# A change to a kernel

A Trainium2 kernel in raw Bass. Each change is traced through the code before it is run; then its result is given, and at the end why.

## The inputs

From the reference program:

~~~python
D_MODEL = 1024
BATCH = 1
SEQ = 1024
DEPTH = 2
DEC_BATCH = 1
DEC_SEQ = 32
PAST_LEN = 512
CHUNK = 64
N_EVEN = (DEPTH + 1) // 2
N_ODD = DEPTH // 2
SSM_WIDTH = D_MODEL // 2
SSM_GROUP = 16
SSM_GROUPS = SSM_WIDTH // SSM_GROUP
SSM_STATE = 64
DT_MIN = 1e-3
DT_MAX = 1e-1
HEAD_DIM = 64
N_HEADS = (D_MODEL // 2) // HEAD_DIM
N_KV_HEADS = 2
GQ = N_HEADS // N_KV_HEADS
WINDOW = 128
WINDOW_CHUNKS = WINDOW // CHUNK
ROPE_THETA = 10000.0
EVEN_IN = SSM_WIDTH + (N_HEADS + 2 * N_KV_HEADS) * HEAD_DIM
CONV_WIDTH = 3
N_MEM = 256
X_HEADS = 4
X_HEAD_DIM = D_MODEL // X_HEADS
D_FF = 2816
EPS = 1e-6
NEG = -1e30
kernel_name = 'hybrid_s5_swa_shortconv_stream_step'
F32 = jnp.float32
~~~

The reference program's inputs, by name, type and shape:

~~~text
x_prompt: float32 [1, 1024, 1024]
x_sample: float32 [1, 32, 1024]
mem_prompt: float32 [1, 256, 1024]
cache_win_k: float32 [1, 1, 128, 2, 64]
cache_win_v: float32 [1, 1, 128, 2, 64]
state_ssm_re: float32 [1, 1, 32, 64]
state_ssm_im: float32 [1, 1, 32, 64]
state_conv_mix: float32 [1, 1, 2, 1024]
state_conv_ffn: float32 [2, 1, 2, 2816]
cache_mem_k: float32 [2, 1, 256, 4, 256]
cache_mem_v: float32 [2, 1, 256, 4, 256]
norm_mix: float32 [2, 1024]
norm_xattn: float32 [2, 1024]
norm_ffn: float32 [2, 1024]
norm_final: float32 [1024]
w_in_even: float32 [1, 1024, 1280]
w_out_even: float32 [1, 1024, 1024]
ssm_a_re: float32 [1, 32, 64]
ssm_a_im: float32 [1, 32, 64]
ssm_log_dt: float32 [1, 32, 64]
ssm_b_re: float32 [1, 32, 64, 16]
ssm_b_im: float32 [1, 32, 64, 16]
ssm_c_re: float32 [1, 32, 16, 64]
ssm_c_im: float32 [1, 32, 16, 64]
ssm_d: float32 [1, 32, 16]
w_glu: float32 [1, 512, 512]
attn_sinks: float32 [1, 8]
w_in_odd: float32 [1, 1024, 3072]
conv_mix_w: float32 [1, 3, 1024]
w_out_odd: float32 [1, 1024, 1024]
xattn_wq: float32 [2, 1024, 1024]
xattn_wkv: float32 [2, 1024, 2048]
xattn_wo: float32 [2, 1024, 1024]
ffn_w_up: float32 [2, 1024, 5632]
ffn_conv_w: float32 [2, 3, 2816]
ffn_w_down: float32 [2, 2816, 1024]
~~~

## The kernel

This version passes the check below. Parts that the changes do not touch are left out, as marked.

~~~python
from contextlib import ExitStack
import numpy as np
import concourse.bass as bass
from concourse import mybir
F32, F32R, I32 = mybir.dt.float32, mybir.dt.float32r, mybir.dt.int32
ALU = mybir.AluOpType
ACT = mybir.ActivationFunctionType
AX = mybir.AxisListType
P = 128
D, KT = 1024, 8
SEQ, DEC = 1024, 32
NCH, CW = 3, 352
TW = NCH * CW
# ... lines 14 to 16 left out
HEADS = 4
CK, NCK = 8, SEQ // 8
CC = NCK + 1 + DEC // CK
NEG = -1e30
BLK = 1024
VALUE_BANKS = ((4, 5), (0, 3))
# ... lines 23 to 29 stand in the diff
_n = _t = 0
for _name, _b, _tl in PHASES:
    N0[_name], T0[_name] = _n, _t
    _n, _t = _n + _b, _t + _tl
STREAM, NBLOCKS = _n, _n + 2 * PAIRED + PAIRED_C + KV_LATER
NEXT = {a[0]: b[0] for a, b in zip(PHASES, PHASES[1:])}
COLS = {}
_c = 0
for _name, _w in [("g_mix0", 8), ("g_x0", 8), ("g_f0", 8), ("g_mix1", 8), ("g_x1", 8), ("g_f1", 8), ("g_fin", 8),
                  ("cm_w", 24), ("cm_s", 16), ("cf_w0", 66), ("cf_s0", 44), ("cf_w1", 66), ("cf_s1", 44),
                  ("sink", 8), ("a_re", 16), ("a_im", 16), ("log_dt", 16), ("h0_re", 16), ("h0_im", 16)]:
    COLS[_name] = (_c, _w)
# ... lines 42 to 48 stand in the diff
D_SLOTS = {"g": (3, 2, 1, 0), "v": (0, 1, 2, 3)}
BANKS = {"g": dict(b1=0, b2=1, x0=2, x1=3, b3=4, b4=5), "v": dict(b1=6, b3=7, b2=0, x0=1, x1=2, b4=3)}
MIXER_PAIRS = ("0B", "1C", "1V", "1B", "2C", "2V", "2B", "3C", "3V", "3B")
MIXER_SLOTS = {x: "gv"[j % 2] for j, x in enumerate(MIXER_PAIRS)}
MIXER_BANKS = {x: "g" if x[1] == "C" else "v" for x in MIXER_PAIRS}
PRODUCTS = ("P1", "P5", "P6", "X0", "P7", "P2", "X1", "P3", "P4")
class Steps:
    def __init__(self, sem, names, before=0, start=0):
        self.sem, self.n = sem, len(names)
        self.k = {x: start + before * len(names) + i + 1 for i, x in enumerate(names)}
    def at(self, name, i=0):
        return self.sem, i * self.n + self.k[name]
GAIN = {"inp": "g_mix0", "x0": "g_x0", "f0": "g_f0", "c1": "g_mix1", "x1": "g_x1", "f1": "g_f1", "fin": "g_fin"}
QSLOT = {"k": 0, "q0": 1, "q1": 0, "q2": 1, "q3": 0}
ADDS = {"out": 32, "x0": 32, "f0": 88, "c1": 32, "x1": 32, "f1": 88}
# ... lines 64 to 69 left out
def build(nc, a):
    with ExitStack() as ctx:
# ... lines 72 to 81 left out
            def put(name, shape, dt=F32):
                t = place(name, shape, dt, offset=pos[0])
                pos[0] += (4 * int(np.prod(shape[1:])) + 31) // 32 * 32
                assert pos[0] <= limit, (name, pos[0] - limit)
                return t
# ... lines 87 to 89 left out
        X = place("X", [P, KT, TW])
# ... lines 91 to 104 left out
        LNV = place("LNV", [P, TW])
# ... lines 106 to 112 left out
        put = region(arena, end)
# ... lines 114 to 121 left out
        put = region(16512, xh_off)
# ... lines 123 to 128 left out
        q_off = arena + 4 * 4 * CK * CC
        put = region(q_off, q_off + 4 * 4 * TW)
# ... lines 131 to 135 left out
        put = region(end - 4128, end)
        CR, CI = put("CR", [P, 16, 16]), put("CI", [P, 16, 16])
        DD = place("DD", [16, 512], offset=end - 4128)
        AS = put("AS", [P, 17, 16])
        ASI = put("ASI", [P, 16], I32)
        AR = put("AR", [P, 16, 9])
        put = region(16512, xh_off)
        later = [put(f"WK{x}", [P, BLK]) for x in range(2, 6)]
        MR2 = put("MR2", [P, KT, NMEM])
        WK = [put(f"WK{x}", [P, BLK]) for x in range(2)] + later
        put = region(arena, end)
        UJ = put("UJ", [P, 4, CK, CC])
        Q = put("Q", [P, 4, TW])
        KB = put("KB", [P, 1408])
        VB = put("VB", [P, 11, P])
# ... lines 151 to 156 stand in the diff
        put("QS", [P, 4, P])
        put("OS", [P, 512])
        put = region(hh_off, hh_end)
        COS, SIN = put("COS", [P, TW]), put("SIN", [P, TW])
        QR = put("QR", [P, 2, TW])
        UG = place("UG", [P, 32, CC], offset=arena)
        SB = place("SB", [P, 2, 8, 256], offset=wh_off)
        PT = place("PT", [P, 8, 2, P], offset=rstd_off)
        put = region(xh_off, x_end)
# ... lines 166 to 170 left out
        TMR = place("TMR", [P, CK, 512], offset=hh_off)
        put = region(hh_off, hh_end)
        S1, S2 = put("S1", [P, 16, NCK + DEC // CK]), put("S2", [P, 16, NCK + DEC // CK])
        GY = place("GY", [P, 4, TW], offset=hh_off)
        put = region(arena + 4 * 4 * CK * CC, end)
        GH, GL = put("GH", [P, 4, TW], F32R), put("GL", [P, 4, TW], F32R)
        put = region(arena, end)
# ... lines 178 to 186 left out
        put = region(arena + 46 * 1024, end)
        C2, RSTD2 = put("C2", [P, TW]), put("RSTD2", [P, TW])
        put = region(arena, end)
# ... lines 190 to 194 left out
        RA, ST = put("RA", [P, BLK]), put("ST", [P, 512])
        PS = ctx.enter_context(nc.psum_tensor("PS", [P, 8, 512], F32))
        def pset(s):
            return PS[:, 3 * s:3 * s + 3, 0:CW]
# ... lines 199 to 202 left out
        def raw_of(x, op):
            first, second = (WR[:, 0, :], WR[:, 1, :]) if x == "g" else (LNV[:, 0:BLK], RA[:])
            return {"A11": first[:, 0:512], "A12": first[:, 512:], "A21": second[:, 0:512], "A22": second[:, 512:], "S1": ST[:], "S2": ST[:],
                    "S3": first[:, 0:512], "S4": first[:, 512:]}[op]
        def down_raw(h, x="v"):
            return ((WR[:, 0, :], WR[:, 1, :]) if x == "g" else (LNV[:, 0:BLK], RA[:]))[h // 2].rearrange("p (k c) -> p k c", k=2)[:, :, (h % 2) * 256:(h % 2) * 256 + 256]
        def as_down(x):
            return x.rearrange("p (k c) -> p k c", k=2)
        def early_t4(k):
            return LNV[:, k * CW:(k + 1) * CW] if k < 3 else RA[:, 0:CW]
# ... lines 213 to 227 left out
        def last_square(c, o):
            return chunk(SQ[:, o // NCH, :], o % NCH) if o < 6 else chunk((C2, RSTD2)[c % 2], o - 6)
        def token_chunk(x, c):
            return chunk(x, (2, 1, 0)[c])
        def tiled(x):
            return x.rearrange("p (c w) -> p c w", c=NCH)
        def chunk(x, c):
            return x[:, c * CW:(c + 1) * CW]
# ... lines 236 to 239 left out
        tile_done = sem("tile_done")
# ... lines 241 to 245 left out
        par_vec, par_pe, par_act = (sem("par_" + x) for x in ("vec", "pe", "act"))
        c_ld, b_ld, d_ld = sem("par_c_load"), sem("par_b_load"), sem("par_d_load")
        zero_out, rot_out, cm_out, tm_out = sem("zeros_out"), sem("rotations_out"), sem("cm_out"), sem("tm_out")
# ... lines 249 to 251 left out
        NORMS = ["inp", "x0", "f0", "c1", "x1", "f1", "fin"]
        n_act, n_sum, n_lo, n_tot, n_rs = {}, {}, {}, {}, {}
        for q in NORMS:
            n_act[q] = Steps(sem(f"norm_{q}_act"), [s + str(m) for m in range(KT) for s in ({"inp": ["sq", "hi"], "fin": ["sq"]}.get(q, ["sq", "hi"]))])
            if q == "fin":
                n_act[q] = Steps(n_act[q].sem, [f"sq{j}" for j in range(NCH * KT)])
            n_sum[q] = sem(f"norm_{q}_sum")
            n_lo[q] = sem(f"norm_{q}_lo")
            n_tot[q] = sem(f"norm_{q}_total")
            n_rs[q] = sem(f"norm_{q}_rstd")
        add = {q: sem(f"add_{q}") for q in ADDS}
# ... lines 263 to 269 stand in the diff
                names += [x]
            elif x != "VT":
                names += [x]
        ivec = Steps(sem("inp_vec"), names)
        iact = Steps(sem("inp_act"), [x + s for x in INP for s in {"u": "PS", "V": "ab"}.get(x[0], "")])
        zeroed, tm_made = sem("mixer_zeroed"), sem("tm_made")
        mix_ld, uj_out, ug_in = sem("mix_loads"), sem("u_to_dram"), sem("u_by_group")
# ... lines 277 to 296 left out
        for l in (0, 1):
# ... lines 298 to 310 left out
            xp[l] = Steps(sem(f"x{l}_pe"), skew([("S", 0), ("T", 2)], 11, {4: "Vs", 8: "Va"}, "Vb") + ["Vc"])
# ... lines 312 to 314 left out
            xe[l] = Steps(sem(f"x{l}_queries"), [f"e{j}" for j in range(2 * NCH)])
# ... lines 316 to 365 left out
        for g in range(4):
# ... lines 367 to 369 left out
            else:
                early = ["C" + x for x in ("U2", "x0p", "x0", "U3", "C22", "r22", "C11", "x1p", "x1", "C12", "r12", "C21", "r21")]
                early += ["cqp0", "cqs0", "cqp1", "cqs1"]
                early += ["V" + x for x in ("U2", "x0p", "x0", "U3", "C22", "m22", "C11", "x1p", "x1", "C12", "m12")] + ["w0", "st0", "a0", "VC21", "Vm21", "b0", "c0"]
# ... lines 374 to 389 left out
        st_out = {q: sem(f"{q}_state_out") for q in ("f0", "c1", "f1")}
        outs = sem("outputs")
        fin, last_tile = sem("fin_y"), sem("last_tiles")
        mark = {"R": 60, "H": 62, "S": 66, "inp": KT - 1}
        block = ctx.enter_context(nc.Block())
        @block.vector
        def _(dv):
# ... lines 397 to 431 left out
            R = [AS[:, k, :] for k in range(17)]
# ... lines 433 to 450 left out
            dt, rho, th, cs, sn, k, r, z, p, sg = R[0:10]
# ... lines 452 to 477 left out
            def norm_lo(q, m):
                dv.wait_ge(*n_act[q].at(f"hi{m}"))
                dv.scalar_tensor_tensor(out=XL[:, m, :], in0=(XR if q == "inp" else X)[:, m, :], scalar=col(GAIN[q], m), in1=XH[:, m, :].bitcast(F32),
                                        op0=ALU.mult, op1=ALU.subtract).then_inc(n_lo[q], 1)
            def last_adds(ph, first_tile, nxt):
                for m in range(KT + 1):
                    if m < KT:
                        dv.wait_ge(tile_done, first_tile + m)
                        dv.wait_ge(add[ph], ADDS[ph] - 2 * KT + m + 1)
                        dv.tensor_tensor(tiled(X[:, m, :]), tiled(X[:, m, :]), pset(m % 2), ALU.add).then_inc(add[ph], 1)
# ... lines 488 to 493 left out
            for n in range(low[0] - 1, N0["inp"]):
                if n >= low[0]:
                    kv_low(n)
                while split < KT and NORM_AT[split] + 4 <= n:
                    norm_lo("inp", split)
                    split += 1
            assert split == KT
            low[0] = N0["inp"]
            do_sum = chain(n_sum["inp"])
# ... lines 503 to 505 left out
            assert mark["inp"] == do_sum.count[0]
# ... lines 507 to 519 left out
            def first_powers():
# ... lines 521 to 530 left out
                for i in range(3):
                    o = (ERP[:, :, 1], EIP[:, :, 1]) if i == 2 else (cs, sn)
                    cmul(*o, cs, sn, cs, sn, *R[12:16])
# ... lines 534 to 554 left out
            def input_weights():
                lr, li = col("a_re", 0, 16), col("a_im", 0, 16)
                nr, den, d2, fr, fi, q1, q2 = R[10:17]
# ... lines 558 to 563 left out
                do(dv.tensor_tensor(q1, nr, lr, ALU.mult))
                do(dv.tensor_tensor(q2, ai, li, ALU.mult))
                do(dv.tensor_tensor(fr, q1, q2, ALU.add))
                do(dv.tensor_tensor(fr, fr, den, ALU.mult))
                do(dv.tensor_tensor(q1, ai, lr, ALU.mult))
                do(dv.tensor_tensor(q2, nr, li, ALU.mult))
                do(dv.tensor_tensor(fi, q1, q2, ALU.subtract))
# ... lines 571 to 588 left out
                do(dv.tensor_tensor(PI[:], pw(AR, 0), ch(BBI), ALU.mult))
                do(dv.tensor_tensor(T3[:], pw(AI, 0), ch(BBR), ALU.mult))
                mark["P"] = do(dv.tensor_tensor(PI[:], PI[:], T3[:], ALU.add))
            def impulse_rows():
                dv.wait_ge(par_kr, 1)
                do(dv.tensor_copy(KR[:], PS[:, 6, :]))
# ... lines 595 to 611 stand in the diff
                    if x in ("q2", "q3"):
                        dv.wait_ge(*ivec.at({"q2": "rot_q0", "q3": "rot_q1"}[x]))
                    dv.tensor_tensor(tiled(QR[:, QSLOT[x], :]), ps, tiled(RSTD[:]), ALU.mult).then_inc(ivec.sem, 1)
                elif x == "v":
                    dv.tensor_tensor(tiled(VTT[:]), ps, tiled(RSTD[:]), ALU.mult).then_inc(ivec.sem, 1)
                elif x[0] == "u":
                    t = int(x[1])
                    zero(dv.memset(UJ[:, t, :, NCK:NCK + 1], 0.0))
                    if t:
                        dv.wait_ge(*iact.at(f"u{t - 1}S"))
                    dv.tensor_tensor(tiled(LNV[:]), ps, tiled(RSTD[:]), ALU.mult).then_inc(ivec.sem, 1)
                elif x[0] == "R":
# ... lines 624 to 632 stand in the diff
                        dv.tensor_tensor(KB[:, 1280:1312], LNV[:, S0:TW], qr[:, S0:TW], ALU.add).then_inc(ivec.sem, 1)
                    else:
                        dv.tensor_tensor(dst, dst, qr, ALU.add).then_inc(ivec.sem, 1)
                if x == "u0":
                    rotations((1, 2, 4, 8, 16, 32))
                elif x == "u1":
                    mark["E"] = rotations((64,))
                    zero_pads()
                elif x == "u2":
                    input_weights()
                elif x == "u3":
                    powers_re()
                elif x == "Rk":
                    powers_im()
                elif x == "q0":
                    readout_re()
                elif x == "q1":
                    readout_im()
                elif x == "Rq0":
                    impulse_rows()
            def att(k, s, nq=P, kind=1, values=True, scores=True, between=None):
# ... lines 654 to 667 left out
                if scores:
# ... lines 669 to 671 left out
                    dv.tensor_reduce(SMX[0:nq, s, 0:8], SB[0:nq, s], AX.X, ALU.max).then_inc(aa_vec.sem, 1)
# ... lines 673 to 693 left out
            dv.tensor_copy(TM[:].rearrange("p g (j h) -> p j g h", j=CK), TMR[:].rearrange("p j (g h) -> p j g h", g=32)).then_inc(tm_made, 1)
            def scans(t0):
                dv.wait_ge(ssm_rot, 12 + 6 * (t0 // 4))
                for lo, w, init in ((1, NCK, None), (NCK + 2, DEC // CK, ("h0_re", "h0_im"))):
# ... lines 698 to 709 left out
            for j in range(4):
                h, l = (HH, HL) if j < 2 else (XH, XL)
                dv.wait_ge(*glu_act.at(f"bh{j}"))
                dv.tensor_tensor(l[:, j, :], Q[:, j, :], h[:, j, :].bitcast(F32), ALU.subtract).then_inc(glu_vec.sem, 1)
            def out_add(c, tile):
                m = c % KT
                dv.wait_ge(tile_done, tile)
                if c >= KT:
                    dv.wait_ge(add["out"], c - KT + 1)
                dv.tensor_tensor(tiled(X[:, m, :]), tiled(X[:, m, :]), pset(m % 2), ALU.add).then_inc(add["out"], 1)
            dv.wait_ge(x_back, 16 * KT)
            for c in range(16):
                out_add(c, T0["outb"] + c + 1)
# ... lines 723 to 726 left out
            for j in range(4):
                dv.wait_ge(*glu_act.at(f"sig{j}"))
                dv.wait_ge(*glu_vec.at(f"gl{j}"))
                dv.tensor_tensor(GY[:, j, :], GY[:, j, :], LNV[:], ALU.mult).then_inc(glu_vec.sem, 1)
                dv.wait_ge(*glu_act.at(f"hi{j}"))
                dv.tensor_tensor(XL[:, 4 + j, :], GY[:, j, :], XH[:, 4 + j, :].bitcast(F32), ALU.subtract).then_inc(glu_vec.sem, 1)
            for c in range(16, 24):
                out_add(c, T0["outa"] + c - 15)
            last_adds("out", T0["outa"] + 9, "x0")
            def cross(l, prev, nxt):
                q, v, ac, te = f"x{l}", xv[l], xa[l], xp[l]
                t0 = T0[q]
                def take(i, j, bank, tile):
                    if j % NCH == 2:
                        dv.wait_ge(tile_done, tile)
                    elif not (isinstance(i, int) and i == 0):
                        dv.wait_ge(xc[l], i * 4 + ((0, 1, 0, 2, 3)[j] - 3))
                    dv.scalar_tensor_tensor(out=chunk(XQ[:, j // NCH, :], j % NCH), in0=PS[:, bank, 0:CW], scalar=1.0 / 16, in1=chunk(RSTD, j % NCH),
# ... lines 745 to 755 left out
                def attend(i, more=True):
                    tile = i * 10 + (t0 + 3)
                    for k in range(12):
                        t = k
                        if t < 9:
# ... lines 761 to 764 left out
                            dv.tensor_reduce(NX[0:nq, t % 3, 1:2], PS[0:nq, t % 2, 0:NMEM], AX.X, ALU.max, negate=True).then_inc(v.sem, 1)
# ... lines 766 to 794 left out
                def round_(i):
                    attend(i)
                    for m in range(KT):
# ... lines 798 to 802 left out
                        dv.wait_ge(tile_done, i * 10 + (t0 + 5 + m))
                        if not (isinstance(i, int) and i == 0):
                            dv.wait_ge(add[q], i * 8 + (m - 7))
                        dv.tensor_tensor(tiled(X[:, m, :]), tiled(X[:, m, :]), pset(m % 2), ALU.add).then_inc(add[q], 1)
                dv.wait_ge(tile_done, t0 + 1)
                dv.wait_ge(n_rs[q], 6)
                for j in range(NCH):
                    take(0, j, j, t0 + 1)
                def take_second(x, c):
                    dv.wait_ge(*{"s": (xq[l], 1), "a": (xq[l], 2), "b": (tile_done, t0 + 2)}[x])
# ... lines 813 to 848 left out
            def ffn(l, nxt):
# ... lines 850 to 861 left out
                def gate(e, tile):
                    dv.wait_ge(tile_done, tile)
                    if e == 0:
                        dv.wait_ge(n_rs[q], 6)
                    dv.tensor_tensor(tiled(GF[:, e, 2:TW + 2]), pset(0), tiled(RSTD[:]), ALU.mult).then_inc(v0.sem, 1)
# ... lines 867 to 870 left out
                def hid(e, tile):
                    dv.wait_ge(tile_done, tile)
                    dv.wait_ge(*v0.at(f"sm{e}"))
                    dv.tensor_tensor(tiled(TAPF[:, e, 0:TW]), pset(1), tiled(TAPF[:, e, 0:TW]), ALU.mult).then_inc(v0.sem, 1)
                def last_token_sum():
                    dv.wait_ge(*past(ft_lo[l], 3))
                    for k in range(4):
                        dv.scalar_tensor_tensor(out=early_t4(k), in0=chunk(X[:, k + 4, :], 0), scalar=col(GAIN[q], k + 4), in1=TR[:, 1, k, :],
# ... lines 879 to 894 left out
                def group(g, last=False):
# ... lines 896 to 918 left out
                    def down_add(m):
# ... lines 920 to 922 left out
                        dv.tensor_tensor(tiled(X[:, m, :]), tiled(X[:, m, :]), pset(m % 2), ALU.add).then_inc(add[q], 1)
# ... lines 924 to 966 left out
            def final():
                def scale(c, o):
                    if o == 0:
                        dv.wait_ge(n_rs["fin"], 2 * c + 2)
                    x = token_chunk(X[:, o, :], c)
                    dv.scalar_tensor_tensor(out=x, in0=x, scalar=col("g_fin", o), in1=chunk(RSTD, c), op0=ALU.mult, op1=ALU.mult).then_inc(fin, 1)
                for j in range(NCH * KT):
# ... lines 974 to 977 left out
                    x = token_chunk(X[:, o, :], c)
# ... lines 979 to 981 left out
                dv.wait_ge(add["f1"], 80 + NCH * KT)
# ... lines 983 to 985 left out
            def conv(nxt):
# ... lines 987 to 1005 left out
                def plain(e):
                    dv.wait_ge(tile_done, t0 + 2 * e + 1)
                    if e == 0:
                        dv.wait_ge(n_rs[q], 6)
                    op(tiled(GF[:, e, 2:TW + 2]), pset(0), tiled(RSTD[:]), ALU.mult)
                    op(samples(e), PS[:, 2, CW - DEC:CW], RSTD[:, S0:TW], ALU.mult, v.at(f"0ccp{e}"))
                    again(0, e, v.at(f"0ccs{e}"))
                    dv.wait_ge(tile_done, t0 + 2 * e + 2)
# ... lines 1014 to 1018 left out
                def last_token_sum():
                    dv.wait_ge(*past(ft_lo["c"], 3))
                    for k in range(4):
                        dv.scalar_tensor_tensor(out=early_t4(k), in0=chunk(X[:, k + 4, :], 0), scalar=col(GAIN[q], k + 4), in1=TR[:, 1, k, :],
# ... lines 1023 to 1025 left out
                def first_pair(g):
# ... lines 1027 to 1029 left out
                    op(GF[:, 0, 2 + 2 * CW:2 + SEQ], b["x0"][:, 0:SEQ - 2 * CW], RSTD[:, 2 * CW:SEQ], ALU.mult, te.at(x + "X0"))
                    op(samples(0), b["x0"][:, CW - DEC:CW], RSTD[:, S0:TW], ALU.mult)
# ... lines 1032 to 1041 left out
                def down_add(g, m):
# ... lines 1043 to 1045 left out
                    dv.tensor_tensor(tiled(X[:, m, :]), tiled(X[:, m, :]), pset(m % 2), ALU.add).then_inc(add[q], 1)
                def second_pair(g):
# ... lines 1048 to 1050 left out
                    op(GF[:, 0, 2 + 2 * CW:2 + SEQ], b["x0"][:, 0:SEQ - 2 * CW], GF[:, 0, 2 + 2 * CW:2 + SEQ], ALU.mult, te.at(x + "X0"), v.at(f"{g}cqs1"))
                    op(samples(0), b["x0"][:, CW - DEC:CW], samples(0), ALU.mult)
# ... lines 1053 to 1073 left out
                def third_pair(g, filled):
# ... lines 1075 to 1092 left out
                    op(tapc(0, 2), b["x0"], tapc(0, 2), ALU.mult, te.at(x + "X0"), v.at(f"{g}sm0"))
# ... lines 1094 to 1128 left out
            cross(0, "out", "f0")
# ... lines 1130 to 1135 left out
        def _(pe):
# ... lines 1137 to 1140 left out
            def tile_a(n, s, pset_i, kt=KT, lhs=None, H=XH, L=XL, wait_lo=True, split=None, rest=None):
                if wait_lo:
                    pe.wait_ge(w_lo, n + 1)
                for k in range(kt):
# ... lines 1145 to 1147 left out
                    for c in range(NCH):
# ... lines 1149 to 1152 left out
                mm.then_inc(tile_done, 1)
            def block_b(n, s, marks, H=HH, L=HL, k0=0):
                pe.wait_ge(w_lo, n + 1)
                for o in range(4):
# ... lines 1157 to 1159 left out
                    for k in range(2):
                        wh, wl = lhs(k)
                        for c in range(NCH):
                            mm = mms(PS[:, 3 * (o % 2) + c, 0:CW], wh, wl, chunk(H[:, k0 + k, :], c), chunk(L[:, k0 + k, :], c),
                                     k == 0, k == 1)
                    mm.then_inc(tile_done, 1)
# ... lines 1166 to 1191 left out
            def quad(part, q, first=False):
                for s in range(4):
# ... lines 1194 to 1210 left out
                                mm = mms(PS[:, VALUE_BANKS[s // 2][mt], 0:256], MH[:, k, o], ML[:, k, o], h[:, w], l[:, w],
                                         k == 0, k == KT - 1)
                    mm.then_inc(tile_done, 1)
            quad(0, 0, True)
            quad(0, 1)
            quad(1, 2)
# ... lines 1217 to 1228 stand in the diff
                    pe.wait_ge(*ivec.at("v"))
                    for t in range(9):
# ... lines 1231 to 1243 stand in the diff
                    n += 1
                    if j == 0:
                        norm_total("inp", (0, 1))
            def read_out(g):
                t, o = g // 2, PS[:, g % 8, 0:CC]
                pe.matmul(o, TM[:, g, :], UG[:, g, :], start=True, stop=False)
# ... lines 1250 to 1267 left out
            def att(k, s, nq=P, values=True, scores=True, vb=None, pair=None):
                j, z, nj = k - 1, 1 - s, P if scores else DEC
                if scores:
                    if k:
                        pe.wait_ge(*aa_vec.at("s3", j))
                    else:
                        pe.wait_ge(*ivec.at("rot_q3"))
                        pe.wait_ge(zeroed, mark["Z"])
                        pe.wait_ge(mix_ld, 96)
                    cols = slice(S0, TW) if nq < P else slice(k * P, k * P + P)
                    keys = slice(1152, 1408) if nq < P else slice(k * P, k * P + 256)
                    for a in range(2):
                        for i in range(2):
                            for g in range(2):
                                r = slice(64 * g, 64 * g + 64)
                                mm = pe.matmul(PS[0:nq, 2 * a + g, 256 * i:256 * i + 256], Q[r, 2 * a + i, cols], KB[r, keys],
# ... lines 1284 to 1299 left out
                if k == 1:
                    pe.wait_ge(*iact.at("VTb"))
# ... lines 1302 to 1332 left out
            for x in ("sin_q2", "sin_q3"):
                pe.wait_ge(*ivec.at(x))
# ... lines 1335 to 1359 left out
            n = N0["outb"]
# ... lines 1361 to 1364 left out
            n = N0["glu"]
# ... lines 1366 to 1376 left out
            n = N0["outa"]
# ... lines 1378 to 1381 left out
            def down_tile(s, o, ps, ready=None):
                for k in range(2):
# ... lines 1384 to 1386 left out
                    for c in range(NCH):
                        mm = mms(PS[:, 3 * ps + c, 0:CW], WH[:, s, w], WL[:, s, w], chunk(HH[:, k, :], c), chunk(HL[:, k, :], c),
                                 k == 0, k == 1)
                mm.then_inc(tile_done, 1)
            def cross(l):
# ... lines 1392 to 1401 left out
                def half_chunk(i, h):
# ... lines 1403 to 1407 left out
                    for k in range(4 * (h % 2), 4 * (h % 2) + 4):
                        w = slice(k * P, (k + 1) * P)
                        mm = mms(PS[:, 6 + j % 2, 0:CW], WH[:, s, w], WL[:, s, w], chunk(XH[:, k, :], j % NCH), chunk(XL[:, k, :], j % NCH),
                                 k == 0, k == KT - 1)
                    if h % 2:
                        mm.then_inc(tile_done if j % NCH == 2 else xc[l], 1)
# ... lines 1414 to 1467 left out
                def first_output(nb, c):
# ... lines 1469 to 1473 left out
                    if c == 2:
                        mm.then_inc(tile_done, 1)
                def queries(nb):
# ... lines 1477 to 1482 left out
                    for x, c in ORDER:
# ... lines 1484 to 1488 left out
                        mm.then_inc(tile_done if x == "b" else xq[l], 1)
# ... lines 1490 to 1512 left out
            def a_tile(n, s, ps, free, wait_x=None, rest=None):
                pe.wait_ge(w_lo, n + 1)
                pe.wait_ge(*free)
                tile_a(0, s, ps, wait_lo=False, split=wait_x, rest=rest)
# ... lines 1517 to 1611 left out
            def tail_down(nb, q, base, first, second, bank, third, fourth):
# ... lines 1613 to 1631 left out
                piece(0, 1, 0, False).then_inc(tile_done, 1)
                piece(1, 1, 0, False).then_inc(tile_done, 1)
# ... lines 1634 to 1673 left out
            def conv():
                q, n, v, ac, te, lo = "c1", N0["c1"], cv, ca, fp["c"], flo["c"]
                a_tile(n, 0, 0, (add["f0"], 87), wait_x=q)
                a_tile(n + 1, 1, 1, (add["f0"], 88), rest=q)
# ... lines 1678 to 1700 left out
                def pair(x, free):
                    def at(name):
                        if name in free:
                            pe.wait_ge(*free[name])
                        if x == "0B" and name in ("P5", "P6", "P7", "P4"):
                            pe.wait_ge(*past(ft_lo["c"], {"P5": 4, "P6": 5, "P7": 6, "P4": 8}[name]))
# ... lines 1707 to 1755 left out
        def _(sp):
# ... lines 1757 to 1772 left out
            for s in (0, 1):
                sp.wait_ge(w_lo, N0["inp"] - 3 + s)
                sp.dma_start(WR[:, s, :], a["w"][N0["inp"] + KV_LATER + s]).then_inc(w_raw[s], 16)
# ... lines 1776 to 1786 left out
            def ffn_stream(l, skipped):
# ... lines 1788 to 1794 left out
                def group(g, more):
# ... lines 1796 to 1800 left out
                    sp.dma_start(LNV[:, 0:BLK], block(g, 1)).then_inc(raw[2][0], 16)
# ... lines 1802 to 1807 left out
                    sp.dma_start(LNV[:, 0:BLK], block(g, 3)).then_inc(raw[2][0], 16)
# ... lines 1809 to 1862 left out
            sp.wait_ge(tile_done, T0["outb"])
            for t, nm in ((ER, "er"), (EI, "ei")):
                sp.dma_start(t[:], a[nm]).then_inc(ssm_ld, 16)
            sp.wait_ge(*ivec.at("rot_q3"))
            sp.wait_ge(tm_out, 16 * CK)
# ... lines 1868 to 1877 left out
            sp.wait_ge(ssm_rot, mark["R"])
            sp.dma_start(CM[1][:].rearrange("p g m -> p (g m)"), a["cm"][:, 1]).then_inc(cm_ld, 16)
            sp.wait_ge(k2_done, 8)
            for m in range(KT):
                sp.dma_start(X[:, m, :], a["x"][:, m, :]).then_inc(x_back, 16)
# ... lines 1883 to 1886 left out
            sp.wait_ge(y_out, 16 * CK)
# ... lines 1888 to 1893 left out
            for c, o0, o1 in [(c, o, o + 4) for c in range(NCH) for o in (0, 4)]:
                sp.wait_ge(fin, KT * c + o1)
                w = slice((2 - c) * CW, (3 - c) * CW)
                sp.dma_start(a["y"][:, o0:o1, w], X[:, o0:o1, w]).then_inc(outs, 16)
            sp.wait_ge(outs, 16 * 2 * NCH)
        @block.gpsimd
        def _(pool):
# ... lines 1901 to 1918 left out
            pool.wait_ge(w_lo, N0["inp"])
# ... lines 1920 to 1953 left out
            for k, (h, c) in enumerate(((HR, NCK), (HI, NCK), (HR, CC), (HI, CC))):
# ... lines 1955 to 1971 left out
            def ffn_blocks(l):
# ... lines 1973 to 2037 left out
                for k0, k1 in ((0, 3), (3, 4)):
                    src = LNV[:].rearrange("p (k c) -> p k c", k=3) if k0 == 0 else RA[:, 0:CW].unsqueeze(1)
                    pool.tensor_tensor(XL[:, k0:k1, CW:2 * CW], src, XH[:, k0:k1, CW:2 * CW].bitcast(F32), ALU.subtract).then_inc(ft_lo[l][0], 1)
# ... lines 2041 to 2046 left out
            def mixer_blocks():
# ... lines 2048 to 2098 left out
                for k0, k1 in ((0, 3), (3, 4)):
                    src = LNV[:].rearrange("p (k c) -> p k c", k=3) if k0 == 0 else RA[:, 0:CW].unsqueeze(1)
                    pool.tensor_tensor(XL[:, k0:k1, CW:2 * CW], src, XH[:, k0:k1, CW:2 * CW].bitcast(F32), ALU.subtract).then_inc(ft_lo["c"][0], 1)
# ... lines 2102 to 2112 left out
            def last_sums():
                for c in range(NCH):
# ... lines 2115 to 2119 left out
            for ph, nxt in (("out", "x0"), ("x0", "f0"), ("f0", "c1"), ("c1", "x1"), ("x1", "f1"), ("f1", "fin")):
# ... lines 2121 to 2123 left out
                elif ph[0] == "f":
                    ffn_blocks(int(ph[1]))
                elif ph == "c1":
# ... lines 2127 to 2140 left out
        def _(act):
            def hi_block(n, s):
                act.wait_ge(w_raw[s], (n - s) * 8 + (16 - 8 * N0["inp"]))
                act.activation(WH[:, s, :], WR[:, s, :], ACT.Copy).then_inc(w_hi, 1)
            def step(n, s, tiles):
                act.wait_ge(tile_done, tiles)
                hi_block(n + 2, s)
            def norm_tile(q, m, x_final):
                act.wait_ge(*x_final)
                if q == "inp":
# ... lines 2151 to 2153 left out
                if q != "inp":
                    if m >= 2:
                        act.wait_ge(n_sum[q], m - 1)
                    act.activation(SQ[:, m % 2, :], X[:, m, :], ACT.Square).then_inc(n_act[q].sem, 1)
                if q != "fin":
                    act.activation(XH[:, m, :], X[:, m, :], ACT.Copy, scale=col(GAIN[q], m)).then_inc(n_act[q].sem, 1)
            def rstd(q):
                for c in range(NCH):
                    act.wait_ge(n_tot[q], c + 1)
                    act.activation(chunk(LNV[:], c), PS[:, 6 + c % 2, 0:CW], ACT.Ln, bias=EPSC[:], scale=1.0 / D).then_inc(n_rs[q], 1)
                act.wait_ge(n_rs[q], 3)
                for c in range(NCH):
                    act.activation(chunk(RSTD[:], c), chunk(LNV[:], c), ACT.Exp, scale=-0.5).then_inc(n_rs[q], 1)
# ... lines 2167 to 2173 left out
            def kv_block(part, q, s):
                act.wait_ge(tile_done, q * 4 + (s + 1))
                if q != 3:
                    kv_hi(s, q + 1)
                elif s < 2:
                    hi_block(N0["inp"] + s, s)
# ... lines 2180 to 2182 left out
                elif s % 2:
# ... lines 2184 to 2186 left out
            def input_powers():
                act.wait_ge(tile_done, T0["outb"])
# ... lines 2189 to 2198 left out
            for part in range(2):
                for q in (2 * part, 2 * part + 1):
                    for s in range(4):
# ... lines 2202 to 2205 left out
                        if b in NORM_AT:
                            m = NORM_AT.index(b)
                            norm_tile("inp", m, (x_ld[m], 16))
# ... lines 2209 to 2212 left out
            act.dma_start(COS[:], a["cos"]).then_inc(mix_ld, 16)
            act.dma_start(SIN[:], a["sin"]).then_inc(mix_ld, 16)
            for s in kv_out:
                act.wait_ge(s, 16)
            for t, nm in ((BR, "b_re"), (BI, "b_im")):
                act.dma_start(t[:], a[nm]).then_inc(b_ld, 16)
            act.dma_start(ROT[:], a["rot"]).then_inc(mix_ld, 16)
            act.dma_start(MASK[:], a["mask"]).then_inc(mix_ld, 16)
# ... lines 2221 to 2232 stand in the diff
                    act.wait_ge(tile_done, T0["inp"] + j + 1)
                    act.wait_ge(zeroed, mark["Z"])
                    act.activation(VB[:, 1:9, :].rearrange("p (b s) c -> p b (s c)", b=2), PS[:, 3 * s:3 * s + 2, :], ACT.Copy).then_inc(iact.sem, 1)
                    act.activation(VB[0:DEC, 10, :], PS[0:DEC, 3 * s + 2, 0:P], ACT.Copy).then_inc(iact.sem, 1)
                if x == "u3":
                    act.wait_ge(par_vec, mark["E"])
                    for d, t in ((a["er"], ERP), (a["ei"], EIP)):
                        act.dma_start(d, t[:]).then_inc(rot_out, 16)
                if x == "q0":
                    act.wait_ge(uj_out, 16)
                    for r in range(CK):
                        act.dma_start(UG[16 * (7 - r):16 * (7 - r) + 16, :, :], a["uj"].rearrange("g c j k -> j c g k")[r]).then_inc(ug_in, 16)
                if x == "Rq0":
                    act.wait_ge(par_vec, mark["C"])
                    act.dma_start(DD[:], a["d_diag"]).then_inc(d_ld, 16)
                    for ri, t in enumerate((T1, T2)):
                        for h in range(2):
                            act.dma_start(pair_rows(ri, h, h), t[64 * h:64 * h + 64].rearrange("p t j h -> p t (j h)")).then_inc(cm_out, 16)
                if x == "q3":
                    act.wait_ge(par_vec, mark["K"])
# ... lines 2253 to 2258 stand in the diff
                    act.activation(UJ[:, t, :, 0:NCK], LNV[:, 0:SEQ].rearrange("p (c j) -> p j c", j=CK), ACT.Copy).then_inc(iact.sem, 1)
                    act.activation(UJ[:, t, :, NCK + 1:CC], LNV[:, S0:TW].rearrange("p (c j) -> p j c", j=CK), ACT.Copy).then_inc(iact.sem, 1)
                if x == "u3":
                    act.wait_ge(*iact.at("u3S"))
                    act.dma_start(a["uj"].rearrange("(t g) c j k -> (g c) t (j k)", g=8), UJ[:].rearrange("p t j c -> p t (j c)")).then_inc(uj_out, 16)
                if x == "q1":
                    act.wait_ge(*ivec.at("rotS_k"))
# ... lines 2266 to 2269 left out
            def queries(k, nq=P):
                cols = slice(S0, TW) if isinstance(k, int) and k == 8 else slice(k * P, k * P + P) if isinstance(k, int) else bass.ds(k * P, P)
                return Q[:, :, cols]
# ... lines 2273 to 2282 left out
            def att(k, s, nq=P, values=True, scores=True):
                j, z, nj = k - 1, 1 - s, P if scores else DEC
                if values:
                    for b, nm in enumerate(("PTa", "PTb")):
# ... lines 2287 to 2295 left out
                if values:
                    act.wait_ge(*ab_pe.at("PV", j))
                    act.nop(nofuse=True)
                    act.activation(Q[:, :, S0:TW] if not scores else queries(j), PS[:, 6, 0:4 * nj].rearrange("p (j q) -> p j q", j=4),
# ... lines 2300 to 2316 left out
            for s in (0, 1):
                hi_block(N0["outb"] + s, s)
            for g in range(32):
                act.wait_ge(ssm_y, 1 + g)
                act.activation(UG[:, g, :], PS[:, g % 8, 0:CC], ACT.Copy).then_inc(ssm_act, 1)
                if g in (11, 19):
# ... lines 2323 to 2325 left out
                    act.activation(HH[:, j, :], Q[:, j, :], ACT.Copy).then_inc(glu_act.sem, 1)
            act.wait_ge(ssm_act, 32)
            for j in (2, 3):
                act.activation(XH[:, j, :], Q[:, j, :], ACT.Copy).then_inc(glu_act.sem, 1)
            act.dma_start(a["ssm_new"], SMALL[:]).then_inc(small_out, 16)
            act.wait_ge(k2_out, 16 * 8)
            n = N0["outb"]
            for b in range(2):
                step(n + b, b, T0["outb"] + 4 * b + 4)
            act.wait_ge(*glu_vec.at("bl3"))
            act.wait_ge(y_in, 16)
            for j in range(4):
                act.activation(GY[:, j, 0:SEQ].rearrange("p (c j) -> p c j", j=CK), UJ[:, j, :, 0:NCK].rearrange("p j c -> p c j"),
                               ACT.Gelu_apprx_tanh).then_inc(glu_act.sem, 1)
                act.activation(GY[:, j, S0:TW].rearrange("p (c j) -> p c j", j=CK), UJ[:, j, :, NCK + 1:CC].rearrange("p j c -> p c j"),
# ... lines 2341 to 2343 left out
            for b in (2, 3):
                step(n + b, b % 2, T0["outb"] + 4 * b + 4)
            n = N0["glu"]
            for o in range(4):
                act.wait_ge(tile_done, T0["glu"] + o + 1)
                if o:
                    act.wait_ge(*glu_vec.at(f"mul{o - 1}"))
                act.activation(tiled(LNV[:]), pset(o % 2), ACT.Sigmoid).then_inc(glu_act.sem, 1)
                if o % 2:
                    step(n + o // 2, o // 2, T0["glu"] + o + 1)
                act.wait_ge(*glu_vec.at(f"mul{o}"))
                act.activation(XH[:, 4 + o, :], GY[:, o, :], ACT.Copy).then_inc(glu_act.sem, 1)
            def last_norm(ph, n, t, nxt, whole=None):
                for b in range(2):
                    for m in range(4 * b, 4 * b + 4):
                        if whole and m == 6:
                            act.wait_ge(tile_done, whole)
# ... lines 2361 to 2363 left out
            n, t = N0["outa"], T0["outa"]
            for b in range(2):
                step(n + b, b % 2, t + 4 * b + 4)
            last_norm("out", n + 2, t + 8, "x0", whole=T0["x0"])
            def cross(l, nxt):
                q, v, ac, te = f"x{l}", xv[l], xa[l], xp[l]
                n, t0 = N0[q], T0[q]
                def loads(h):
                    for st, src in ((0, "memkv"), (1, "smemkv")):
                        act.dma_start(KX[:, st].rearrange("p d m -> p (d m)"), a[src][2 * l][:, bass.ds(h * 512, 512)]).then_inc(xld[l], 16)
                        act.dma_start(VX[:, st].rearrange("p d m e -> p (d m e)"), a[src][2 * l + 1][:, bass.ds(h * 512, 512)]).then_inc(xld[l], 16)
                def inputs_high(i):
# ... lines 2376 to 2379 left out
                    for x, (_, c) in enumerate(ORDER):
# ... lines 2381 to 2435 left out
            def ffn(l, nxt):
# ... lines 2437 to 2461 left out
                for j, h, c in ((2, 0, 1), (0, 0, 0), (1, 4, 1)):
                    for k in range(4):
                        act.activation(TR[:, j, k, :], chunk(X[:, h + k, :], c), ACT.Copy, scale=col(GAIN[q], h + k)).then_inc(ft_hi[l][0], 1)
# ... lines 2465 to 2472 left out
                half_high("g", "A11", 0, past(raw[0], 16), (tile_done, t0 + 3))
                half_high("g", "S1", 0, lo.at("gsumS1", 0))
                half_high("g", "S2", 0, lo.at("gsumS2", 0), (tile_done, t0 + 4))
# ... lines 2476 to 2478 left out
                act.activation(XH[:, 0:3, CW:2 * CW], LNV[:].rearrange("p (k c) -> p k c", k=3), ACT.Copy).then_inc(ft_hi[l][0], 1)
# ... lines 2480 to 2538 left out
            def final():
                def root(c):
                    act.wait_ge(n_tot["fin"], c + 1)
                    act.activation(chunk(LNV[:], c), PS[:, 6 + c % 2, 0:CW], ACT.Ln, bias=EPSC[:], scale=1.0 / D).then_inc(n_rs["fin"], 1)
                    act.wait_ge(n_rs["fin"], 2 * c + 1)
                    act.activation(chunk(RSTD[:], c), chunk(LNV[:], c), ACT.Exp, scale=-0.5).then_inc(n_rs["fin"], 1)
                for c in range(NCH):
                    for o in range(KT):
# ... lines 2547 to 2551 left out
                        act.activation(last_square(c, o), token_chunk(X[:, o, :], c), ACT.Square).then_inc(n_act["fin"].sem, 1)
# ... lines 2553 to 2555 left out
            def conv(nxt):
# ... lines 2557 to 2598 left out
                for j, h, c in ((2, 0, 1), (0, 0, 0), (1, 4, 1)):
                    for k in range(4):
                        act.activation(TR[:, j, k, :], chunk(X[:, h + k, :], c), ACT.Copy, scale=col(GAIN[q], h + k)).then_inc(ft_hi["c"][0], 1)
# ... lines 2602 to 2613 left out
                act.activation(XH[:, 0:3, CW:2 * CW], LNV[:].rearrange("p (k c) -> p k c", k=3), ACT.Copy).then_inc(ft_hi["c"][0], 1)
# ... lines 2615 to 2640 left out
                for g in (1, 2, 3):
# ... lines 2642 to 2646 left out
                    free = behind(f"{g}V")
# ... lines 2648 to 2652 left out
                    free = [te.at(f"{g}d{o}") for o in (1, 3, 5, 7)]
# ... lines 2654 to 2669 left out
def _layout(i):
# ... lines 2671 to 2680 left out
    inp = {"k": kblocks(k)[0], "v": kblocks(v)[0]}
# ... lines 2682 to 2717 left out
    def put(name, x):
        c, n = COLS[name]
        cols[:, c:c + n] = x.reshape(P, n)
# ... lines 2721 to 2803 left out
~~~

## The check

Each version is built for the chip and then run in the instruction-level simulator with its race detector on. The run must end, and the outputs must be finite and agree with the reference within bounds. A version can fail by a data race, a semaphore race, a deadlock, NaN or inf, wrong values, a read of memory that it has not written, or a refusal by the build. The simulator fills memory that was never written with NaN and refuses most reads of bytes that still belong to an earlier tile. The race detector takes semaphore waits and drains, with what follows from them, as order. Queue order serves between TensorE's matmuls and transposes, except in the row-tile case below; on another engine it does not order a compute instruction's write after an earlier compute instruction's read, whatever the distance. It also counts as data races, when nothing orders them, two engines on one PSUM bank and 32-partition quadrant, reads included; two matmuls from different row tiles of one tiling mode into one bank and quadrant; and two Pool instructions in which different Q7 cores both read or both write the same 16 partitions, the cores being counted from each operand's start partition. A wait on an engine's compute instruction covers its earlier compute instructions. Most reads of SBUF or PSUM bytes last written under another tensor's name are refused, padding included.

## Change 1, to the kernel above

~~~diff
--- before.py
+++ after.py
@@ -23,7 +23,7 @@
 KV_PACED = 12
 NORM_AT = (2, 4, 5, 6, 7, 8, 9, 11)
 KV_LATER = 16
-PHASES = [("kv", 16, 16), ("inp", 10, 16), ("outb", 4, 16), ("glu", 2, 4), ("outa", 4, 16), ("x0", 16, 40), ("f0", 6, 12),
+PHASES = [("kv", 16, 16), ("inp", 10, 11), ("outb", 4, 16), ("glu", 2, 4), ("outa", 4, 16), ("x0", 16, 40), ("f0", 6, 12),
           ("c1", 6, 12), ("x1", 16, 40), ("f1", 6, 12)]
 PAIRED, PAIRED_C = 60, 26
 N0, T0 = {}, {}
@@ -42,7 +42,9 @@
     _c += _w
 NCOL = _c
 INP = ["u0", "u1", "u2", "u3", "k", "v", "Rk", "q0", "VT", "q1", "Rq0", "q2", "Rq1", "q3", "Rq2", "Rq3"]
-INP_BLOCKS = [x for x in INP if x[0] != "R" and x != "VT"]
+INP_TILES = [x for x in INP if x[0] != "R"]
+INP_BLOCKS = [x for x in INP_TILES if x != "VT"]
+HALVES = {"R" + x: j for j, x in enumerate(("k", "q0", "q1", "q2", "q3"))}
 A_OPS = ("A11", "S1", "S2", "A12", "S3", "A21", "A22", "S4")
 SLOTS = {"g": dict(A11=0, S1=1, S2=2, A12=3, S3=1, A21=2, A22=0, S4=1),
          "v": dict(A11=3, S1=2, S2=1, A12=0, S3=2, A21=1, A22=3, S4=2)}
@@ -151,6 +153,7 @@
         SMX = put("SMX", [P, 2, 64])
         MASK = put("MASK", [P, 3, 256])
         ROT = put("ROT", [P, P])
+        SIGN = put("SIGN", [P, 1])
         vtt_off = arena + 4 * (4 * CK * CC + 4 * TW + 2 * 1408 + 2 * 64 + 3 * 256 + P)
         VTT = put("VTT", [P, TW])
         KV2 = place("KV2", [P, 512], offset=vtt_off + 2048)
@@ -263,7 +266,7 @@
         names = []
         for x in INP:
             if x == "Rk":
-                names += ["sin_k", "cos_k", "rot_k", "rotS_k"]
+                names += ["sign", "sin_k", "cos_k", "rot_k", "rotS_k"]
             elif x[0] == "R":
                 names += [s + x[1:] for s in ("sin_", "cos_", "rot_")]
             elif x[0] == "u":
@@ -595,17 +598,17 @@
                 dv.wait_ge(d_ld, 16)
                 mark["K"] = do(dv.tensor_tensor(KR[0:16, :], KR[0:16, :], DD[:], ALU.add))
             first_powers()
-            for j, x in enumerate(INP):
-                ps = pset(j % 2)
-                if x != "VT":
+            for x in INP:
+                if x in INP_BLOCKS:
+                    j = INP_TILES.index(x)
+                    ps = pset(j % 2)
                     dv.wait_ge(tile_done, T0["inp"] + j + 1)
-                if j == 0:
+                if x == "u0":
                     dv.wait_ge(n_rs["inp"], 6)
                 if x == "Rk":
                     dv.wait_ge(mix_ld, 96)
-                    dv.wait_ge(*iact.at("u3S"))
-                if x == "Rq3":
-                    dv.wait_ge(tm_out, 16 * CK)
+                    dv.tensor_reduce(SIGN[:], ROT[:], AX.X, ALU.add, negate=True).then_inc(ivec.sem, 1)
+                    dv.wait_ge(*ivec.at("sign"))
                 if x in ("k", "q0", "q1", "q2", "q3"):
                     if x == "q1":
                         dv.wait_ge(*ivec.at("rotS_k"))
@@ -624,9 +627,11 @@
                     y = x[1:]
                     dst = LNV[:] if y == "k" else Q[:, int(y[1]), :]
                     qr = QR[:, QSLOT[y], :]
-                    dv.tensor_tensor(tiled(dst), ps, tiled(SIN[:]), ALU.mult).then_inc(ivec.sem, 1)
-                    dv.wait_ge(*ivec.at(y))
+                    dv.wait_ge(mix_ld, 96 + 64 * (HALVES[x] + 1))
+                    src = dst if y == "q3" else LNV[:]
+                    dv.scalar_tensor_tensor(out=dst, in0=src, scalar=SIGN[:, 0:1], in1=SIN[:], op0=ALU.mult, op1=ALU.mult).then_inc(ivec.sem, 1)
                     dv.tensor_tensor(qr, qr, COS[:], ALU.mult).then_inc(ivec.sem, 1)
+                    dv.wait_ge(*ivec.at("sin_" + y))
                     dv.wait_ge(*ivec.at("cos_" + y))
                     if y == "k":
                         dv.tensor_tensor(KB[:, P:P + SEQ], LNV[:, 0:SEQ], qr[:, 0:SEQ], ALU.add).then_inc(ivec.sem, 1)
@@ -1217,12 +1222,12 @@
             quad(1, 3)
             pe.wait_ge(ld, 32)
             pe.wait_ge(kv_copy, 16)
-            evac = {x: iact.at("VTb") if x == "VT" else ivec.at("sin_" + x[1:] if x[0] == "R" else x) for x in INP}
+            evac = {x: iact.at("VTb") if x == "VT" else ivec.at(x) for x in INP_TILES}
             n = N0["inp"]
-            for j, x in enumerate(INP):
+            for j, x in enumerate(INP_TILES):
                 s = j % 2
                 if j >= 2:
-                    pe.wait_ge(*evac[INP[j - 2]])
+                    pe.wait_ge(*evac[INP_TILES[j - 2]])
                 if x == "q2":
                     impulses()
                 if x == "VT":
@@ -1231,13 +1236,6 @@
                         w = P if t < 8 else DEC
                         c0 = t * P if t < 8 else S0
                         mm = pe.transpose(PS[0:w, 3 * s + t // 4, (t % 4) * P:(t % 4 + 1) * P], VTT[:, c0:c0 + w], IDENT[:])
-                    mm.then_inc(tile_done, 1)
-                elif x[0] == "R":
-                    pe.wait_ge(*ivec.at(x[1:]))
-                    if x == "Rk":
-                        pe.wait_ge(mix_ld, 96)
-                    for c in range(NCH):
-                        mm = pe.matmul(PS[:, 3 * s + c, 0:CW], ROT[:], chunk(QR[:, QSLOT[x[1:]], :], c), start=True, stop=True)
                     mm.then_inc(tile_done, 1)
                 else:
                     tile_a(n, n % 2, s, split="inp" if j == 0 else None, rest="inp" if j == 1 else None)
@@ -2221,12 +2219,14 @@
             act.dma_start(KB[:, 1152:1280], a["past_k"]).then_inc(mix_ld, 16)
             act.dma_start(VB[:, 9, :], a["past_v"]).then_inc(mix_ld, 16)
             n = N0["inp"]
-            for j, x in enumerate(INP):
+            for x in INP:
+                if x[0] != "R":
+                    j = INP_TILES.index(x)
                 if x in INP_BLOCKS:
                     if n < N0["outb"] - 2:
                         step(n, n % 2, T0["inp"] + j + 1)
                     n += 1
-                if j == 0:
+                if x == "u0":
                     rstd("inp")
                 if x == "VT":
                     s = j % 2
@@ -2253,6 +2253,16 @@
                     for i in range(CK):
                         r = 16 * (7 - i)
                         act.dma_start(a["tm"][r:P, i, :], KR[0:P - r, :]).then_inc(tm_out, 16)
+                after = {"k": ("k", iact.at("u3S")), "q0": ("q0", ivec.at("rotS_k")), "Rq0": ("q1", ivec.at("sin_q0")),
+                         "Rq1": ("q2", ivec.at("sin_q1")), "q3": ("q3", (tm_out, 16 * CK))}
+                if x in after:
+                    y, free = after[x]
+                    act.wait_ge(*ivec.at(y))
+                    act.wait_ge(mix_ld, 96 + 64 * HALVES["R" + y])
+                    act.wait_ge(*free)
+                    dst = Q[:, 3, :] if y == "q3" else LNV[:]
+                    for r in range(0, P, 32):
+                        act.dma_start(dst[r:r + 32], QR[r + (32, -32)[r // 32 % 2]:r + (64, 0)[r // 32 % 2], QSLOT[y], :]).then_inc(mix_ld, 16)
                 if x[0] == "u":
                     t = int(x[1])
                     act.wait_ge(*ivec.at(x))
~~~

### Trace

1. The hunks, in order.
- PHASES: `inp` has 11 tiles instead of 16, so T0 of every later phase drops by 5.
- INP_TILES (11 names), INP_BLOCKS (10), HALVES (k, q0..q3 to 0..4).
- `SIGN = put("SIGN", [P, 1])` directly after ROT; `vtt_off` is unchanged.
- ivec names gain `sign`.
- Vector loop: tile index from INP_TILES; SIGN from a reduction of ROT; the sine product now reads LNV or Q in place of PSUM.
- PE: rotation matmuls removed, evac per tile.
- Act: tile index; 4 DMAs per rotation from QR into LNV or Q[:,3], on mix_ld.

2. Tile counts. INP_TILES is u0 u1 u2 u3 k v q0 VT q1 q2 q3, indices 0 to 10, so 11 `tile_done` increments from PE (VT's `mm.then_inc` stays, the others come from `tile_a`). PHASES has 11. Vector waits T0+j+1 with the same index, and so does Act. The counts agree.

3. PSUM sets. j=6 (q0) set 0, VT j=7 set 1, q1 j=8 set 0, q2 set 1, q3 set 0. PE for j waits for evac of j-2: VT waits for v, q1 for q0, q2 for VTb, q3 for q1. VT's Act copy uses `s = j % 2` with j from INP_TILES, hence 1, matching PE. The Vector loop skips VT. No bank is reused before its evacuation.

4. Is the sign right? The old product was ROT.T @ q. For rotate-half, ROT[i+32, i] = -1 and ROT[i, i+32] = +1 for i below 32. Row i sums to +1, negated -1; row i+32 sums to -1, negated +1. The output at i is -q[i+32], so SIGN[i] = -1 fits. The DMA source for r=0 is rows 32:64, r=32 rows 0:32, r=64 rows 96:128, r=96 rows 64:96. Values are consistent, given that rotation; the contents of `a["rot"]` are not printed.

5. Operands. `tensor_reduce(... ALU.add, negate=True)` has SBUF input and output; `scalar_tensor_tensor` takes a [P,1] fp32 scalar and two SBUF inputs starting at partition 0. The reduction waits for mix_ld 96, so ROT has landed, and Vector waits for `sign` before using it as scalar. These are legal.

6. mix_ld as a shared semaphore. The six loads give 96. Before each quartet Act waits 96 + 64*HALVES: k 96, q0 160, q1 224, q2 288, q3 352. So no quartet is in flight with the previous one. Vector waits for 160, 224, ... 416, each full. The Trainium skill's DMA page warns about two DMAs in flight sharing a semaphore; here the wait asks for the whole sum, which closes it.

7. Deadlock? Act at `Rq0` waits for q1 and sin_q0. Vector runs q1, then Rq0: sin_q0 needs mix_ld 224, issued by Act at `q0` after ivec q0 and rotS_k, both earlier in Vector's list. At `Rq1` Act waits for q2 and sin_q1; Vector's sin_q1 needs 288, issued at Act's `Rq0`. For q3, Act waits for tm_out 128, whose DMAs are issued earlier in the same pass and need mark K, made at Vector's Rq0. No cycle.

8. LNV and QR reuse. The k quartet writes LNV after u3S; q0's after rotS_k, which follows the KB adds; q1's after sin_q0; q2's after sin_q1. QR slot 0 is rewritten by q1 after rotS_k, slot 1 by q2 after rot_q0; the cosine product overwrites QR only after the quartet's mix_ld count. Ordered.

9. Where does SIGN lie? `region(arena, end)` puts UJ, Q, KB, VB, SMX, MASK, ROT. Bytes: UJ 4*8*133*4 = 17024; Q 16896; KB 5632; VB 5632; SMX 512; MASK 3072; ROT 512. All are multiples of 32, so no padding. The sum is 49280, and SIGN begins at arena + 49280. `vtt_off` = arena + 4*(4256 + 4224 + 2816 + 128 + 768 + 128) = arena + 4*12320 = arena + 49280. The same byte: SIGN is VTT[:,0].

10. Is VTT live when SIGN is written? Order in INP: k, v, Rk, q0, VT. Vector writes VTT at `v`, then at `Rk` writes SIGN over column 0. The PE transpose with t=0 reads `VTT[:, 0:128]` at VT, after the q0 tile. So the value of token 0 is destroyed before the transpose if Vector is not delayed.

11. Does anything order the two? PE waits `ivec.at("v")` and evac v, both satisfied by v, which comes before `sign` in the ivec names. Its q0 tile waits for k and for w_lo. None names `sign`. In the other direction, the reduction waits only for mix_ld 96, which Act's loads raise without the transposes. So the SIGN write and the PE read of the same four bytes per partition are unordered: a data race on every schedule.

12. Consequences besides. In likely time the reduction comes first (PE still has a whole q0 tile to run), so the read would also meet bytes last written under SIGN's name, and token 0's V would be wrong. If the transpose ran first, the values would survive, but the pair would still be unordered.

13. Remaining: QS and OS shift up by 32 bytes; the limit `end` is not printed. PE's waits on `sin_q2` and `sin_q3` keep valid names.

14. Weighing: the protocol of the swap holds, but SIGN aliases the live VTT. The missing order holds on any schedule, so a data race is forecast first.

Verdict before the run: it fails with a data race (chance of passing: 4 in 100).

### Result

The version passed the check. It also gave the right result on a Trainium2 chip.

## Why change 1 passed

A near version failed with a data race:

~~~text
RaceCondition: Single-core race (core 0)
WRITE(T3_82) without proper synchronization with prior op WRITE(Q_104) that updates mix_loads to 176, but this WRITE only waited on mix_loads >= 160. The prior op is SDMA packets on HWDGE queue of Activation (qActDynamicHW) engines 0,1,2,3,4,5,6,7,8,9,10,11,12,13,14,15 (#35 on engine 0).
Prior Instruction I-17037 : ACT DMACopy wait:S[mix_loads]>=160 out=[dt.float32@Q_104_set:[[4224, 32], [1, 1056]]] in=[dt.float32@QR_117_set+68640:[[2112, 32], [1, 1056]]] queue=qActDynamicHW mode=Copy oob_is_err=True cce_op=AluOpType.bypass single_packet=False ant_dge_precooked=False  update:S[mix_loads]+=16
[cut]
~~~

From that version to this one:

~~~diff
--- before.py
+++ after.py
@@ -629,5 +629,6 @@
                     qr = QR[:, QSLOT[y], :]
                     dv.wait_ge(mix_ld, 96 + 64 * (HALVES[x] + 1))
-                    dv.scalar_tensor_tensor(out=dst, in0=dst, scalar=SIGN[:, 0:1], in1=SIN[:], op0=ALU.mult, op1=ALU.mult).then_inc(ivec.sem, 1)
+                    src = dst if y == "q3" else LNV[:]
+                    dv.scalar_tensor_tensor(out=dst, in0=src, scalar=SIGN[:, 0:1], in1=SIN[:], op0=ALU.mult, op1=ALU.mult).then_inc(ivec.sem, 1)
                     dv.tensor_tensor(qr, qr, COS[:], ALU.mult).then_inc(ivec.sem, 1)
                     dv.wait_ge(*ivec.at("sin_" + y))
@@ -2253,14 +2254,14 @@
                         r = 16 * (7 - i)
                         act.dma_start(a["tm"][r:P, i, :], KR[0:P - r, :]).then_inc(tm_out, 16)
-                if "R" + x in HALVES:
-                    act.wait_ge(*ivec.at(x))
-                    act.wait_ge(mix_ld, 96 + 64 * HALVES["R" + x])
-                    if x == "k":
-                        act.wait_ge(*iact.at("u3S"))
-                    if x == "q3":
-                        act.wait_ge(tm_out, 16 * CK)
-                    dst = LNV[:] if x == "k" else Q[:, int(x[1]), :]
+                after = {"k": ("k", iact.at("u3S")), "q0": ("q0", ivec.at("rotS_k")), "Rq0": ("q1", ivec.at("sin_q0")),
+                         "Rq1": ("q2", ivec.at("sin_q1")), "q3": ("q3", (tm_out, 16 * CK))}
+                if x in after:
+                    y, free = after[x]
+                    act.wait_ge(*ivec.at(y))
+                    act.wait_ge(mix_ld, 96 + 64 * HALVES["R" + y])
+                    act.wait_ge(*free)
+                    dst = Q[:, 3, :] if y == "q3" else LNV[:]
                     for r in range(0, P, 32):
-                        act.dma_start(dst[r:r + 32], QR[r + (32, -32)[r // 32 % 2]:r + (64, 0)[r // 32 % 2], QSLOT[x], :]).then_inc(mix_ld, 16)
+                        act.dma_start(dst[r:r + 32], QR[r + (32, -32)[r // 32 % 2]:r + (64, 0)[r // 32 % 2], QSLOT[y], :]).then_inc(mix_ld, 16)
                 if x[0] == "u":
                     t = int(x[1])
~~~

The easiest place to break is the memory under `Q`. `put = region(q_off, q_off + 4 * 4 * TW)` lays other tensors over Q's bytes, and the near version's message pairs `T3_82` with `Q_104`.

There the q0 quartet went straight into `Q[:, int(x[1]), :]` once Vector's q0 product was signalled. The printed DMA fits its first piece: rows 32 onward of QR slot 1 into 32 rows of Q, waiting for mix_loads 160 and raising it to 176. The T3 write had waited only for 160, the count Vector takes at `Rk`. It is likely in `readout_re` or `readout_im`, which Vector runs after q0 and q1; their bodies are left out.

This version uses `dst = Q[:, 3, :] if y == "q3" else LNV[:]`. For q0 to q2 the DMA writes LNV, and Vector's own sine product writes Q at `Rq0` and later, after both readouts in its program. That is where the earlier kernel's sine product also wrote Q. LNV is reused only after `rotS_k`, `sin_q0` and `sin_q1`. The direct q3 write waits for `(tm_out, 16 * CK)`, the wait that Vector formerly had at `Rq3`.

SIGN aliases nothing live: `VTT = put("VTT", [P, TW])` follows it and moves up 32 bytes. The chip run was also right.

The trace in hindsight. Step 9 went wrong: "The same byte: SIGN is VTT[:,0]." Its sum, 49280, is right, but it assumed that VTT is placed at `vtt_off`. The code says `VTT = put("VTT", [P, TW])`, and `put` takes `pos[0]`, which SIGN has already advanced by its 4 bytes rounded up to 32. VTT therefore starts at arena + 49312. Among the printed lines only `KV2 = place("KV2", [P, 512], offset=vtt_off + 2048)` uses `vtt_off`, and its bytes lie beyond SIGN.

Steps 10, 11, 12 and 14 fall with it: no destroyed token and no race with the transpose. Step 13 moves QS and OS by 32 bytes yet overlooks that VTT moves too.

Step 8 closed the LNV and QR reuse soundly, but no step asked what else lives in Q's bytes. `q_off = arena + 4 * 4 * CK * CC` equals Q's start, and this is the risk that the near version met.

To carry over. When a tensor is added to a bump-allocated region, check whether the next one is made by `put` or by `place` before calling two equal offsets an alias. When a DMA takes over a write into overlaid memory, check it against every earlier user of those bytes.
